# A change to a kernel

A Trainium2 kernel in raw Bass. Each change is traced through the code before it is run; then its result is given, and at the end why.

## The inputs

From the reference program:

~~~python
D_MODEL = 1024
BATCH = 1
SEQ = 1024
DEPTH = 2
CTX_LEN = 256
GRID_W = 64
F32 = jnp.float32
GLA_HEADS = 4
GLA_DK = 64
GLA_DV = 64
GLA_GATE_RANK = 16
GLA_GATE_NORM = 16.0
GLA_CHUNK = 64
DIFF_HEADS = 4
DIFF_DH = 32
DIFF_DV = 2 * DIFF_DH
SWA_HEADS = 8
SWA_KV_HEADS = 2
SWA_Q_PER_KV = SWA_HEADS // SWA_KV_HEADS
SWA_DH = 64
WINDOW = 128
BLOCK = 128
ROPE_BASE = 10000.0
GLA_QK_W = GLA_HEADS * GLA_DK
GLA_V_W = GLA_HEADS * GLA_DV
DIFF_QK_W = DIFF_HEADS * 2 * DIFF_DH
DIFF_V_W = DIFF_HEADS * DIFF_DV
SWA_Q_W = SWA_HEADS * SWA_DH
SWA_KV_W = SWA_KV_HEADS * SWA_DH
IN_SPLITS = (GLA_QK_W, GLA_QK_W, GLA_V_W, GLA_V_W, GLA_GATE_RANK, GLA_GATE_RANK,
             DIFF_QK_W, DIFF_QK_W, DIFF_V_W, SWA_Q_W, SWA_KV_W, SWA_KV_W)
IN_WIDTH = 2 * GLA_QK_W + 2 * GLA_V_W + 2 * GLA_GATE_RANK + 2 * DIFF_QK_W + DIFF_V_W + SWA_Q_W + 2 * SWA_KV_W
MIX_WIDTH = GLA_V_W + DIFF_V_W + SWA_Q_W
FFN_HIDDEN = ((8 * D_MODEL // 3 + 255) // 256) * 256
def setup_inputs(seed: int = 0) -> dict:
    key = jax.random.key(seed)
    ks = jax.random.split(key, 20)
    D = D_MODEL
    def nrm(k, shape, s):
        return jax.random.normal(k, shape, F32) * s
    return {
        'x': nrm(ks[0], (BATCH, SEQ, D), 1.0),
        'c': nrm(ks[1], (BATCH, D), 1.0),
        'ctx': nrm(ks[2], (BATCH, CTX_LEN, D), 1.0),
        'c_ctx': nrm(ks[3], (D,), 1.0),
        'w_ada': nrm(ks[4], (DEPTH, D, 6 * D), 0.5 * D ** -0.5),
        'b_ada': nrm(ks[5], (DEPTH, 6 * D), 0.02),
        'w_in': nrm(ks[6], (DEPTH, D, IN_WIDTH), D ** -0.5),
        'w_gla_gate': nrm(ks[7], (DEPTH, 2, GLA_GATE_RANK, GLA_QK_W), GLA_GATE_RANK ** -0.5),
        'b_gla_gate': nrm(ks[8], (DEPTH, 2, GLA_QK_W), 0.1),
        'gla_norm_g': 1.0 + nrm(ks[9], (DEPTH, GLA_DV), 0.02),
        'diff_lambda': nrm(ks[10], (DEPTH, 4, DIFF_DH), 0.1),
        'diff_norm_g': 1.0 + nrm(ks[11], (DEPTH, DIFF_DV), 0.02),
        'swa_sink': nrm(ks[12], (DEPTH, SWA_HEADS), 0.5),
        'w_out': nrm(ks[13], (DEPTH, MIX_WIDTH, D), MIX_WIDTH ** -0.5 * DN_BETA),
        'ln_g': 1.0 + nrm(ks[14], (DEPTH, 2, D), 0.02),
        'ln_b': nrm(ks[15], (DEPTH, 2, D), 0.02),
        'w_ffn_gate': nrm(ks[16], (DEPTH, D, FFN_HIDDEN), D ** -0.5),
        'w_ffn_up': nrm(ks[17], (DEPTH, D, FFN_HIDDEN), D ** -0.5),
        'w_ffn_down': nrm(ks[18], (DEPTH, FFN_HIDDEN, D), FFN_HIDDEN ** -0.5 * DN_BETA),
    }
def setup_inputs(seed=0):
    import zlib
    import numpy as np
    out = dict(_drawn_inputs(seed))
    spreads = {}
    factors = {'ctx': 5.035,
     'b_ada': 4.993,
     'w_gla_gate': 7.588,
     'b_gla_gate': 8.0,
     'gla_norm_g': 51.24,
     'diff_lambda': 8.0,
     'diff_norm_g': 44.266,
     'swa_sink': 200.0}
    for name, (base, spread) in spreads.items():
        noise = np.random.default_rng([zlib.crc32(name.encode()), seed]).standard_normal(out[name].shape)
        drawn = base * np.exp(spread * noise) if base else spread * noise
        out[name] = __import__('jax').numpy.asarray(drawn.astype(out[name].dtype))
    for name, factor in factors.items():
        out[name] = (out[name] * factor).astype(out[name].dtype)
    return out
~~~

## The kernel

This version passes the check below. Parts that the changes do not touch are left out, as marked.

~~~python
import math
from contextlib import ExitStack
import concourse.bass as bass
import concourse.mybir as mybir
F32 = mybir.dt.float32
F32R = mybir.dt.float32r
I32 = mybir.dt.int32
ALU = mybir.AluOpType
ACT = mybir.ActivationFunctionType
AX = mybir.AxisListType
P = 128
LAYERS = 2
D = 1024
KT = D // P
N_CTX, N_LAT = 256, 1024
T = N_CTX + N_LAT
CTX_TILES, LAT_TILES = N_CTX // P, N_LAT // P
TILES = CTX_TILES + LAT_TILES
BANK = 512
# ... lines 20 to 23 left out
FFN_GROUPS = FFN_TILES // 2
# ... lines 25 to 40 left out
DIFF_HEADS, DIFF_DH = 4, 32
SWA_HEADS, SWA_Q_PER_KV, SWA_DH = 8, 4, 64
SWA_KEYS = N_CTX + 3 * P
# ... lines 44 to 58 left out
        self.r, self.units, self.before = r, units, before
# ... lines 60 to 62 left out
def staggered(eng, first, end, units, lag, step, inline=1):
    inline = min(inline, end - first)
    for i in range(first, first + inline):
        for r in range(units):
            step(i, r, Live(r, units, (i - first) * units))
    if end > first + inline:
        with eng.Fori(first + inline, end) as i:
            for r in range(units):
                step(i, r, Live(r, units, None))
    for r in range(units, units + lag):
        step(end - 1, r, Live(r, units, (end - 1 - first) * units))
def allocators(nc, ctx, phase):
    def sb(name, shape, dt=F32):
        return ctx.enter_context(nc.sbuf_tensor(name, shape, dt))
    def ps(name, shape):
        return ctx.enter_context(nc.psum_tensor(name, shape, F32))
    def sem(name):
        return nc.alloc_semaphore(phase + name)
# ... lines 81 to 86 left out
    sb, _, sem = allocators(nc, ctx, f"in_w{layer}_")
    nm = f"in_w{layer}_"
# ... lines 89 to 98 left out
def first_norm(nc, t, res):
    with nc.cleanup_on_exit(), ExitStack() as ctx:
        sb, ps, sem = allocators(nc, ctx, "first_")
        uhi, ulo, ident, silu_c, weights = res["uhi"], res["ulo"], res["ident"], res["silu_c"], res["in_weights"]
        MOD_CHUNKS = 4
        WR = 3
        TURNS = 3
        GROUPS = [range(0, 4), range(4, 8), range(8, TILES)]
# ... lines 107 to 116 left out
        mv = sb("first_mv", [P, TILES, 2])
        sd = sb("first_sd", [P, TILES])
        rstd = sb("first_rstd", [P, TILES])
        nmu = sb("first_nmu", [P, TILES])
        eps = sb("first_eps", [P, 1])
        TR = ps("first_tr", [P, TURNS, 2, BANK])
# ... lines 123 to 128 left out
        st_done, mv_done, sd_done, rs_done, nm_done = sem("st_done"), sem("mv_done"), sem("sd_done"), sem("rs_done"), sem("nm_done")
# ... lines 130 to 250 left out
        def _(dve):
            def statistics(i):
                dve.wait_ge(h_in[i], 16)
                for half in range(2):
                    dve.bn_stats(stats[:, i, half, :], h[:, i, half * BANK:(half + 1) * BANK]).then_inc(st_done, 1)
                dve.wait_ge(st_done, 2 * i + 2)
                dve.bn_aggr(mv[:, i, :], stats[:, i, :, :]).then_inc(mv_done, 1)
# ... lines 258 to 284 left out
def norm_tiles(nc, t, res, kind, layer, tiles, last):
    with nc.cleanup_on_exit(), ExitStack() as ctx:
        sb, ps, sem = allocators(nc, ctx, f"norm_{kind}{layer}_")
        nm = f"norm_{kind}{layer}_"
        post = kind != "input"
        attn = kind == "attention"
        modulated = not last
        PROD = 1
        SUM = 2
        NEXT = 3 if post else 1
        SPLIT = NEXT + 1
        first_pair, end_pair = tiles[0] // 2, tiles[-1] // 2 + 1
        streams = [0, 1] if tiles[0] == 0 else [1]
        next_mod = {"input": (layer, 0, 1), "attention": (layer, 3, 4), "ffn": (layer + 1, 0, 1)}[kind]
        gate_at = 2 if attn else 5
# ... lines 300 to 306 stand in the diff
        lnb = sb(nm + "lnb", [P, D]) if post else None
        shift = sb(nm + "shift", [P, 2, KT])
        scale = sb(nm + "scale", [P, 2, KT])
        stats = sb(nm + "stats", [P, 2, 2, 2, 6])
        mv = sb(nm + "mv", [P, 2, 2, 2])
        sd = sb(nm + "sd", [P, 2, 2])
        rstd = sb(nm + "rstd", [P, 2, 2])
        nmu = sb(nm + "nmu", [P, 2, 2])
        eps = sb(nm + "eps", [P, 1])
        if attn:
# ... lines 317 to 321 left out
            Y = ps(nm + "y", [P, 2, D])
            staging = [h[:, 0, :], h[:, 1, :], x[:, 0, :], x[:, 1, :]]
            NS = len(staging)
        TR = ps(nm + "tr", [P, 2, KT, P])
# ... lines 326 to 338 left out
        const_in, eps_set, one_plus = sem("const_in"), sem("eps_set"), sem("one_plus")
# ... lines 340 to 344 left out
        gated, summed = sem("gated"), sem("summed")
        st_done, mv_done, sd_done, rs_done, nm_done, normed = (
            [sem(n + str(j)) for j in range(2)] for n in ("st_done", "mv_done", "sd_done", "rs_done", "nm_done", "normed"))
        centered, h_done = sem("centered"), sem("h_done")
        turned, u_done, u_hi, u_lo = sem("turned"), sem("u_done"), sem("u_hi"), sem("u_lo")
        h_out = [sem(f"h_out{s}") for s in range(2)]
        block = ctx.enter_context(nc.Block())
        const_loads = 16 * ((2 * len(streams) if modulated else 0) + (2 + len(streams) if post else 0))
        def count(i, u):
            return (i - first_pair) * 2 + u + 1
# ... lines 355 to 368 left out
        def src_rows(i, s):
            if kind == "input" or (attn and layer == 0):
                return t["ctx"][s * P:(s + 1) * P, :] if stream(i, s) == 0 else t["x"][bass.ds(i * 2 * P + (s * P - N_CTX), P), :]
            return t["h_mid" if not attn else "h_next"][bass.ds(i * 2 * P + s * P, P), :]
        def dst_rows(i, u):
            if last:
                return t["out"][bass.ds(i * 2 * P + (u * P - N_CTX), P), :]
# ... lines 376 to 382 stand in the diff
        def _(sp):
            def mixed_columns(sp, i, s):
                sp.dma_start(mix[:, 0, :, :], t["mix"].rearrange("(k p) n -> p k n", p=P)[:, :, bass.ds(i * 2 * P + s * P, P)]).then_inc(mix_in, 16)
            if attn:
                mixed_columns(sp, first_pair, 0)
# ... lines 388 to 391 left out
            def step(i, r, live):
# ... lines 393 to 398 left out
                if has_chunk(i, r - MUL, live, MUL):
                    u = r - MUL
                    l, cols = chunk(i, u)
                    bias = t["b_ada"][l:l + 1, cols].to_broadcast([2, BANK])
                    if not isinstance(i, int) or chunk_count(i, u) > 2:
                        wait_apart(sp, row_done, chunk_count(i, u) - 2, sp_passed)
                    sp.dma_start(aB[:, u % 2, :], bias).then_inc(bias_in[u % 2], 16)
                if live(0):
                    s = r % 2
                    if attn and not first_tile(i, r):
                        wait_count(sp, mix_lo, count(i, r) - 1)
                        mixed_columns(sp, i, s)
# ... lines 411 to 417 stand in the diff
                if has_chunk(i, r - BIAS, live, BIAS):
                    u = r - BIAS
                    l, cols = chunk(i, u)
                    rows = t["mod"][l, :, cols]
                    wait_apart(sp, row_done, chunk_count(i, u), sp_passed)
                    sp.dma_start(rows, aR[:, u % 2, :]).then_inc(row_out[u % 2], 16)
            stagger(sp, step)
            if chunked:
                for s in range(2):
# ... lines 427 to 433 stand in the diff
                if attn and live(PROD):
                    u, s = r - PROD, (r - PROD) % 2
                    pe.wait_ge(mix_lo, count(i, u))
                    wait_count(pe, gated, count(i, u) - 2)
                    first = first_tile(i, u)
                    order = [(k, half) for k in range(KT) for half in range(2)] if first else [(k, half) for half in range(2) for k in range(KT)]
                    for k, half in order:
                        if first:
                            pe.wait_ge(wo_lo, k + 1)
                        cols = slice(half * BANK, (half + 1) * BANK)
# ... lines 444 to 446 left out
                if has_chunk(i, r - MUL, live, MUL):
                    u = r - MUL
                    s = u % 2
                    pe.wait_ge(ada_in[s], 16 * (chunk_slot_count(i, u) + 1))
                    wait_count(pe, row_done, chunk_count(i, u) - 2)
# ... lines 452 to 458 stand in the diff
                    wait_count(pe, u_done, count(i, u) - 2)
                    for k in range(KT):
                        mm = pe.transpose(TR[:, s, k, :], x[:, s, k * P:(k + 1) * P], ident[:, :])
                    mm.then_inc(turned, 1)
            if modulated:
                stagger(pe, step)
        @block.vector
        def _(dve):
            if attn:
# ... lines 468 to 473 left out
            def statistics(i, u, j, src):
                s = u % 2
                for half in range(2):
                    dve.bn_stats(stats[:, s, j, half, :], src[:, s, half * BANK:(half + 1) * BANK]).then_inc(st_done[j], 1)
                wait_apart(dve, st_done[j], 2 * count(i, u), passed)
                dve.bn_aggr(mv[:, s, j, :], stats[:, s, j, :, :]).then_inc(mv_done[j], 1)
            def inverse(i, u, j):
                s = u % 2
                dve.wait_ge(sd_done[j], count(i, u))
                dve.reciprocal(rstd[:, s, j:j + 1], sd[:, s, j:j + 1]).then_inc(rs_done[j], 1)
                dve.wait_ge(rs_done[j], count(i, u))
            def normalizers(i, u, j):
                s = u % 2
# ... lines 487 to 493 stand in the diff
                    wait_count(dve, h_out[s], 16 * slot_count(i, u))
                    if modulated:
                        wait_count(dve, normed[1], count(i, u) - 2)
                    if attn:
                        dve.wait_ge(y_done, count(i, u))
                        y = Y[:, s, :]
                    else:
                        y = res["y"][:, bass.ds(i * 2 + u, 1), :].rearrange("p a b -> p (a b)")
                    dve.tensor_tensor(h[:, s, :], y, gate[:, stream(i, u), :], ALU.mult).then_inc(gated, 1)
# ... lines 503 to 517 stand in the diff
                    statistics(i, u, 1, h)
                if not post and live(SPLIT):
                    u, s = r - SPLIT, (r - SPLIT) % 2
                    dve.wait_ge(u_done, count(i, u))
                    dve.tensor_copy(uhi[:, :, bass.ds(i * 2 * P + u * P, P)], x[:, s, :].rearrange("p (k n) -> p k n", k=KT)).then_inc(u_hi, 1)
                if not post and live(NEXT):
                    normalizers(i, r - NEXT, 1)
# ... lines 525 to 533 left out
        def _(act):
# ... lines 535 to 542 left out
            if modulated:
                act.wait_ge(one_plus, 1)
            def deviation(i, u, j):
                s = u % 2
                act.wait_ge(mv_done[j], count(i, u))
                act.activation(sd[:, s, j:j + 1], mv[:, s, j, 1:2], ACT.Sqrt, bias=eps[:, 0:1]).then_inc(sd_done[j], 1)
            def normalize(i, u):
                s = u % 2
                act.wait_ge(nm_done[1], count(i, u))
# ... lines 552 to 578 stand in the diff
                    normalize(i, r - NEXT)
            stagger(act, step)
        @block.gpsimd
        def _(pool):
            pool.memset(eps[:, :], EPS).then_inc(eps_set, 1)
            for st in streams:
                if modulated:
                    for dst, at in ((shift, next_mod[1]), (scale, next_mod[2])):
                        pool.dma_start(dst[:, st, :], t["mod"][next_mod[0], 1 - st, at * D:(at + 1) * D].rearrange("(k p) -> p k", p=P)).then_inc(const_in, 16)
                if post:
                    pool.dma_start(gate[:, st, :], t["mod"][layer, 1 - st:2 - st, gate_at * D:(gate_at + 1) * D].to_broadcast([P, D])).then_inc(const_in, 16)
            if post:
                pool.dma_start(lng[:, :], t["ln_g"][layer, ln_at:ln_at + 1, :].to_broadcast([P, D])).then_inc(const_in, 16)
                pool.dma_start(lnb[:, :], t["ln_b"][layer, ln_at:ln_at + 1, :].to_broadcast([P, D])).then_inc(const_in, 16)
            if not post:
                pool.wait_ge(const_in, const_loads)
            def step(i, r, live):
                if attn and live(0):
# ... lines 597 to 603 stand in the diff
                    pool.tensor_tensor(ulo[:, :, at], x[:, s, :].rearrange("p (k n) -> p k n", k=KT), uhi[:, :, at].bitcast(F32), ALU.subtract).then_inc(u_lo, 1)
            stagger(pool, step)
def input_projection(nc, t, res, layer, begun):
    with nc.cleanup_on_exit(), ExitStack() as ctx:
        sb, ps, sem = allocators(nc, ctx, f"in{layer}_")
        nm = f"in{layer}_"
        uhi, ulo = res["uhi"], res["ulo"]
# ... lines 611 to 622 left out
        gate = sb(nm + "gate", [P, 2, 2, BANK])
# ... lines 624 to 854 left out
    sb, _, sem = allocators(nc, ctx, f"early{layer}_")
    nm = f"early{layer}_"
# ... lines 857 to 869 left out
def gated_linear_attention(nc, t, res, layer, tiles):
    with nc.cleanup_on_exit(), ExitStack() as ctx:
        sb, ps, sem = allocators(nc, ctx, f"gla{layer}_")
        nm = f"gla{layer}_"
        ident = res["ident"]
        H, STEPS, RING = 4, 5, 3
# ... lines 876 to 902 left out
        eps = sb(nm + "eps", [P, 1])
# ... lines 904 to 947 left out
        at = {name: n for n, name in enumerate(order)}
# ... lines 949 to 1392 left out
    sb, _, sem = allocators(nc, ctx, f"local{layer}_")
    nm = f"local{layer}_"
# ... lines 1395 to 1398 left out
        "bias": sb(nm + "bias", [P, 3, SWA_KEYS]),
# ... lines 1400 to 1411 left out
    for half in range(2):
# ... lines 1413 to 1417 left out
def sliding_window_attention(nc, t, res, layer, tiles):
    with nc.cleanup_on_exit(), ExitStack() as ctx:
        sb, ps, sem = allocators(nc, ctx, f"swa{layer}_")
        nm = f"swa{layer}_"
        ident = res["ident"]
        H, J = SWA_HEADS, SWA_Q_PER_KV
        LAG, RING, PTS = 2, 3, 9
        VT = TILES + 1
        scale = SWA_DH ** -0.5
# ... lines 1427 to 1431 left out
        khh, kll, qhl, bias, vT, sink = (local[n] for n in ("khh", "kll", "qhl", "bias", "vT", "sink"))
# ... lines 1433 to 1439 left out
        den2 = sb(nm + "den2", [P, RING, J])
        rden = sb(nm + "rden", [P, RING, J])
# ... lines 1442 to 1448 stand in the diff
        cs = sb(nm + "ada_c", [P, KT, 32])
        SC = ps(nm + "scores", [P, 2, 2 * BANK])
        TR = ps(nm + "tr", [P, 2, BANK])
# ... lines 1452 to 1534 left out
        def _(pe):
# ... lines 1536 to 1570 left out
            def weigh(b, c):
                last = c == key_tiles[2 * b] - 1
# ... lines 1573 to 1725 left out
def differential_attention(nc, t, res, layer, tiles):
    with nc.cleanup_on_exit(), ExitStack() as ctx:
        sb, ps, sem = allocators(nc, ctx, f"diff{layer}_")
        nm = f"diff{layer}_"
        ident = res["ident"]
        H = DIFF_HEADS
# ... lines 1732 to 1734 left out
        scale = DIFF_DH ** -0.5
        first_pair, end_pair = tiles[0] // 2, tiles[-1] // 2 + 1
# ... lines 1737 to 1767 left out
        TR = ps(nm + "tr", [P, 2, BANK])
        const_in, v_in = sem("const_in"), sem("v_in")
# ... lines 1770 to 1895 left out
        def _(act):
            act.dma_start(vT[:, :, :], t["proj"][T_DV * P:(T_DV + 2) * P, 0:T].rearrange("(i p) n -> p i n", p=P)).then_inc(v_in, 16)
            def step(i, r, live):
# ... lines 1899 to 1935 left out
        def _(pool):
# ... lines 1937 to 1940 left out
            def step(i, r, live):
# ... lines 1942 to 1955 left out
        def _(dve):
# ... lines 1957 to 1973 left out
            def step(i, r, live):
                if live(0):
                    maximum(i, r, 0)
                if live(1):
                    u, b = r - 1, (r - 1) % 2
                    at = (tile_of(i, u), slice(u % H, u % H + 1))
# ... lines 1980 to 1984 left out
                if live(WEIGH):
# ... lines 1986 to 1988 left out
                    at = bass.ds(i * 2 * P + u // H * P, P)
# ... lines 1990 to 2012 left out
def swiglu(nc, t, res, layer, last):
    with nc.cleanup_on_exit(), ExitStack() as ctx:
        sb, ps, sem = allocators(nc, ctx, f"ffn{layer}_")
        nm = f"ffn{layer}_"
        uhi, ulo, Y, ident = res["uhi"], res["ulo"], res["y"], res["ident"]
        G = FFN_GROUPS
# ... lines 2019 to 2028 left out
        raw = sb(nm + "raw", [P, 2, D])
        whi = sb(nm + "whi", [P, 3, D], F32R)
        wlo = sb(nm + "wlo", [P, 3, D], F32R)
        sg = sb(nm + "silu", [P, 2, BANK])
        hhi = sb(nm + "hhi", [P, HS, WIDTH], F32R)
        hlo = sb(nm + "hlo", [P, HS, WIDTH], F32R)
        hres = sb(nm + "hres", [P, D])
# ... lines 2036 to 2042 stand in the diff
        mv = sb(nm + "mv", [P, 2, 2])
        sd = sb(nm + "sd", [P, 2])
        rstd = sb(nm + "rstd", [P, 2])
        nmu = sb(nm + "nmu", [P, 1])
        eps = sb(nm + "eps", [P, 1])
        GT = ps(nm + "gate", [P, 2, BANK])
        UP = ps(nm + "up", [P, 2, BANK])
        ACC = ps(nm + "acc", [P, 2, BANK])
        TR = ps(nm + "tr", [P, KT, P])
# ... lines 2052 to 2055 left out
        const_in, gate_in, h_in, h_out = sem("const_in"), sem("gate_in"), sem("h_in"), sem("h_out")
        left_in = [sem(f"left_in{m}") for m in range(4)]
        eps_set, one_plus = sem("eps_set"), sem("one_plus")
        gated, summed, centered, h_done = sem("gated"), sem("summed"), sem("centered"), sem("h_done")
# ... lines 2060 to 2067 stand in the diff
        def stream(k):
            return 0 if all_tiles[k] < CTX_TILES else 1
        def x_of(k):
            return xs[(k - NT) % 2] if k >= NT else x
        def turned_of(k):
            return turns[(k - NT) % 2] if k >= NT else TR
        def chunks_of(q, f):
            whole = passes[q // G]
# ... lines 2076 to 2107 left out
        def _(sp):
# ... lines 2109 to 2114 left out
            def load_residual(k):
                if k:
                    sp.wait_ge(summed, k)
                tt = all_tiles[k]
                if k == 0 or stream(k) != stream(k - 1):
                    sp.dma_start(gate[:, :], t["mod"][layer, 1 - stream(k):2 - stream(k), 5 * D:6 * D].to_broadcast([P, D])).then_inc(gate_in, 16)
                sp.dma_start(hres[:, :], t["h_mid"][tt * P:(tt + 1) * P, :]).then_inc(h_in, 16)
            def store(k):
                tt = all_tiles[k]
# ... lines 2124 to 2134 stand in the diff
                if q - 1 - G in group_of:
                    store(norm_tile(q - 1))
# ... lines 2137 to 2142 left out
            load_weight(Q - 1, DOWN[1])
            sp.wait_ge(w_ready, Q * 6)
# ... lines 2145 to 2150 stand in the diff
            sp.wait_ge(h_out, 16 * (NT + NL))
        @block.scalar
        def _(act):
# ... lines 2154 to 2172 left out
            def deviation(k, j):
                act.wait_ge(mv_done[j], k + 1)
                if k:
                    act.wait_ge(rs_done[j], k)
                act.activation(sd[:, j:j + 1], mv[:, j, 1:2], ACT.Sqrt, bias=eps[:, 0:1]).then_inc(sd_done[j], 1)
            def normalize(k):
# ... lines 2179 to 2184 stand in the diff
                for i in range(KT):
# ... lines 2186 to 2192 stand in the diff
                k = norm_tile(q)
                turning = k is not None and not last
# ... lines 2195 to 2200 stand in the diff
                    deviation(k, 1)
                    normalize(k)
                split(q, GATE[1])
# ... lines 2204 to 2209 stand in the diff
                    modulate(k)
                silu(q, 1)
# ... lines 2212 to 2215 left out
            def high_part(k):
                at = slice(all_tiles[k] * P, (all_tiles[k] + 1) * P)
# ... lines 2218 to 2232 left out
        def _(pool):
            pool.memset(eps[:, :], EPS).then_inc(eps_set, 1)
            if not last:
# ... lines 2236 to 2243 stand in the diff
                pool.tensor_tensor(wlo[:, w % 3, :], raw[:, w % 2, :], whi[:, w % 3, :].bitcast(F32), ALU.subtract).then_inc(w_ready, 1)
            def hidden(q, f):
                for c, (t0, tn) in enumerate(chunks_of(q, f)):
# ... lines 2247 to 2250 left out
                    pool.tensor_tensor(hlo[:, s, columns(q, f, c)], sg[:, n % 2, 0:tn], hhi[:, s, columns(q, f, c)].bitcast(F32), ALU.subtract).then_inc(hid_ready, 1)
            def low_part(k):
                at = slice(all_tiles[k] * P, (all_tiles[k] + 1) * P)
                pool.wait_ge(u_hi, k + 1)
                pool.tensor_tensor(ulo[:, :, at], x_of(k)[:, :].rearrange("p (k n) -> p k n", k=KT), uhi[:, :, at].bitcast(F32), ALU.subtract).then_inc(u_lo, 1)
# ... lines 2256 to 2261 stand in the diff
                    split(q - 1, DOWN[1])
                split(q, GATE[1])
# ... lines 2264 to 2271 left out
            if not last:
                for m in range(NL):
                    low_part(NT + m)
        @block.tensor
# ... lines 2276 to 2281 stand in the diff
                    mm = pe.transpose(turned_of(k)[:, i, :], x_of(k)[:, i * P:(i + 1) * P], ident[:, :])
                mm.then_inc(turned, 1)
# ... lines 2284 to 2296 left out
            def down(q):
                pe.wait_ge(w_ready, weight(q, DOWN[1]) + 1)
                for n, (c, tt, at) in enumerate(tiles_of(q)):
                    pe.wait_ge(hid_ready, unit(q, 1, c) + 1)
                    for half in range(2):
                        y = y_count(q, n, half)
                        if y > 2:
                            pe.wait_ge(y_added, y - 2)
                        cols, rows = slice(half * BANK, (half + 1) * BANK), slice(at, at + P)
                        for f in range(2):
                            s, w = hidden_slot(q, f), weight(q, DOWN[f]) % 3
# ... lines 2308 to 2317 stand in the diff
            down(Q - 1)
            if not last:
# ... lines 2320 to 2323 left out
        def _(dve):
            def statistics(k, j):
                y = Y[:, all_tiles[k], :]
                for half in range(2):
                    dve.bn_stats(stats[:, j, half, :], y[:, half * BANK:(half + 1) * BANK]).then_inc(st_done[j], 1)
                dve.wait_ge(st_done[j], 2 * (k + 1))
                dve.bn_aggr(mv[:, j, :], stats[:, j, :, :]).then_inc(mv_done[j], 1)
            def inverse(k, j):
                dve.wait_ge(sd_done[j], k + 1)
                if j == 1 and k:
                    dve.wait_ge(normed, k)
                dve.reciprocal(rstd[:, j:j + 1], sd[:, j:j + 1]).then_inc(rs_done[j], 1)
                dve.wait_ge(rs_done[j], k + 1)
# ... lines 2337 to 2339 left out
            def residual(k):
# ... lines 2341 to 2343 left out
                dve.tensor_tensor(y, y, gate[:, :], ALU.mult).then_inc(gated, 1)
# ... lines 2345 to 2349 left out
                dve.scalar_tensor_tensor(y, hres[:, :] if k < NT else residuals[k - NT], ALPHA, y, ALU.mult, ALU.add).then_inc(summed, 1)
                dve.wait_ge(summed, k + 1)
# ... lines 2352 to 2358 stand in the diff
                dve.wait_ge(centered, k + 1)
                dve.scalar_tensor_tensor(y, y, rstd[:, 0:1], lnb[:, :], ALU.mult, ALU.add).then_inc(h_done, 1)
                if not last:
                    dve.wait_ge(h_done, k + 1)
                    statistics(k, 1)
            def high_part(k):
                at = slice(all_tiles[k] * P, (all_tiles[k] + 1) * P)
# ... lines 2366 to 2373 left out
            def accumulate(q, n):
                tt = tiles_of(q)[n][1]
                for half in range(2):
                    cols = slice(half * BANK, (half + 1) * BANK)
                    dve.wait_ge(y_done, y_count(q, n, half))
                    if q % G == 0:
                        dve.tensor_copy(Y[:, tt, cols], ACC[:, half, :]).then_inc(y_added, 1)
                    else:
# ... lines 2382 to 2392 stand in the diff
                    residual(k)
                    shifted(k)
                    if not last:
# ... lines 2396 to 2410 left out
def build(nc, t):
    with ExitStack() as outer:
        outer.enter_context(nc.allow_non_contiguous_dma(reason="columns of modulation and gate biases: a few KB"))
        ident = outer.enter_context(nc.sbuf_tensor("ident", [P, P], F32))
        res = {"ident": ident, "silu_c": outer.enter_context(nc.sbuf_tensor("silu_c", [P, KT, 2], F32))}
# ... lines 2416 to 2422 left out
        def operand(ctx, name):
            res["uhi"] = ctx.enter_context(nc.sbuf_tensor(name + "_uhi", [P, KT, T], F32R))
            res["ulo"] = ctx.enter_context(nc.sbuf_tensor(name + "_ulo", [P, KT, T], F32R))
        everything = list(range(TILES))
        for layer in range(LAYERS):
            last = layer == LAYERS - 1
            tiles = everything[CTX_TILES:] if last else everything
# ... lines 2430 to 2436 left out
            with nc.cleanup_on_exit(), ExitStack() as early:
                res["early"] = early_buffers(nc, early, layer)
                gated_linear_attention(nc, t, res, layer, tiles)
                with nc.cleanup_on_exit(), ExitStack() as local:
                    res["local"] = local_buffers(nc, local, layer)
                    differential_attention(nc, t, res, layer, tiles)
# ... lines 2443 to 2450 stand in the diff
                    with nc.cleanup_on_exit(), ExitStack() as inner:
                        res["in_weights"] = projection_weights(nc, inner, layer + 1)
                        input_projection(nc, t, res, layer + 1, False)
def constants():
    import numpy as np
    f = np.float32
    out = {"ident": np.eye(P, dtype=f)}
# ... lines 2458 to 2465 left out
    for which, dim in enumerate((DIFF_DH, SWA_DH)):
# ... lines 2467 to 2486 left out
    bias = np.zeros((3, P, SWA_KEYS), f)
# ... lines 2488 to 2494 left out
def kernel(x, c, ctx, c_ctx, w_ada, b_ada, w_in, w_gla_gate, b_gla_gate, gla_norm_g, diff_lambda,
# ... lines 2496 to 2502 left out
    at = np.cumsum([0, 256, 256, 256, 256, 16, 16, 256, 256, 256, 512, 128, 128])
# ... lines 2504 to 2535 left out
~~~

## The check

Each version is built for the chip and then run in the instruction-level simulator with its race detector on. The run must end, and the outputs must be finite and agree with the reference within bounds. A version can fail by a data race, a semaphore race, a deadlock, NaN or inf, wrong values, a read of memory that it has not written, or a refusal by the build. The simulator fills memory that was never written with NaN and refuses most reads of bytes that still belong to an earlier tile. The race detector takes semaphore waits and drains, with what follows from them, as order. Queue order serves between TensorE's matmuls and transposes, except in the row-tile case below; on another engine it does not order a compute instruction's write after an earlier compute instruction's read, whatever the distance. It also counts as data races, when nothing orders them, two engines on one PSUM bank and 32-partition quadrant, reads included; two matmuls from different row tiles of one tiling mode into one bank and quadrant; and two Pool instructions in which different Q7 cores both read or both write the same 16 partitions, the cores being counted from each operand's start partition. A wait on an engine's compute instruction covers its earlier compute instructions. Most reads of SBUF or PSUM bytes last written under another tensor's name are refused, padding included.

## Change 1, to the kernel above

~~~diff
--- before.py
+++ after.py
@@ -300,7 +300,7 @@
         ln_at = 0 if attn else 1
         uhi, ulo, ident = res["uhi"], res["ulo"], res["ident"]
         hres = sb(nm + "hres", [P, 2, D]) if post else res["inputs"]["hres"]
-        h = sb(nm + "h", [P, 2, D]) if post else hres
+        h = res["late_h"] if attn else sb(nm + "h", [P, 2, D]) if post else hres
         x = sb(nm + "x", [P, 2, D]) if modulated else None
         gate = sb(nm + "gate", [P, 2, D]) if post else None
         lng = sb(nm + "lng", [P, D]) if post else None
@@ -376,7 +376,9 @@
             return t["h_mid" if attn else "h_next"][bass.ds(i * 2 * P + u * P, P), :]
         def stagger(eng, step):
             back = SPLIT if modulated else NEXT
-            staggered(eng, first_pair, end_pair, 2, back, step, inline=(back + 1) // 2 + (1 if len(streams) == 2 else 0))
+            staggered(eng, first_pair, end_pair, 2, back, step, inline=end_pair - first_pair)
+        def late(i, u):
+            return attn and i == end_pair - 1 and u >= 0
         def first_tile(i, u):
             return isinstance(i, int) and i == first_pair and u == 0
         @block.sync
@@ -411,7 +413,7 @@
                     if post or not isinstance(i, int) or count(i, r) > 2:
                         wait_count(sp, summed if post else normed[1], count(i, r) - 2)
                         sp.dma_start(hres[:, s, :], src_rows(i, s)).then_inc(h_in[s], 16)
-                if post and live(NEXT):
+                if post and live(NEXT) and not late(i, r - NEXT):
                     u = r - NEXT
                     sp.wait_ge(h_done, count(i, u))
                     sp.dma_start(dst_rows(i, u), h[:, u % 2, :]).then_inc(h_out[u % 2], 16)
@@ -427,7 +429,7 @@
                     sp.wait_ge(row_out[s], 16 * (end_pair - first_chunks))
             if post:
                 for s in range(2):
-                    sp.wait_ge(h_out[s], 16 * (end_pair - first_pair))
+                    sp.wait_ge(h_out[s], 16 * (end_pair - first_pair - (1 if attn else 0)))
         @block.tensor
         def _(pe):
             def step(i, r, live):
@@ -452,7 +454,7 @@
                     for k in range(KT):
                         mm = pe.matmul(acc[0:2, s, :], res["silu_c"][:, k, :], aW[:, s, k, :], start=(k == 0), stop=(k == KT - 1))
                     mm.then_inc(product_done, 1)
-                if live(NEXT):
+                if live(NEXT) and not late(i, r - NEXT):
                     u = r - NEXT
                     s = u % 2
                     pe.wait_ge(normed[1], count(i, u))
@@ -487,7 +489,7 @@
                 inverse(i, u, j)
                 dve.scalar_tensor_tensor(nmu[:, s, j:j + 1], mv[:, s, j, 0:1], -1.0, rstd[:, s, j:j + 1], ALU.mult, ALU.mult).then_inc(nm_done[j], 1)
             def step(i, r, live):
-                if post and live(NEXT):
+                if post and live(NEXT) and not late(i, r - NEXT):
                     normalizers(i, r - NEXT, 1)
                 if post and live(SUM):
                     u, s = r - SUM, (r - SUM) % 2
@@ -503,15 +505,16 @@
                     dve.wait_ge(gated, count(i, u))
                     dve.wait_ge(h_in[s], 16 * (slot_count(i, u) + 1))
                     dve.scalar_tensor_tensor(h[:, s, :], hres[:, s, :], ALPHA, h[:, s, :], ALU.mult, ALU.add).then_inc(summed, 1)
-                    dve.wait_ge(summed, count(i, u))
-                    statistics(i, u, 0, h)
-                    dve.wait_ge(mv_done[0], count(i, u))
-                    dve.scalar_tensor_tensor(h[:, s, :], h[:, s, :], mv[:, s, 0, 0:1], lng[:, :], ALU.subtract, ALU.mult).then_inc(centered, 1)
-                    inverse(i, u, 0)
-                    dve.wait_ge(centered, count(i, u))
-                    dve.scalar_tensor_tensor(h[:, s, :], h[:, s, :], rstd[:, s, 0:1], lnb[:, :], ALU.mult, ALU.add).then_inc(h_done, 1)
-                    dve.wait_ge(h_done, count(i, u))
-                    statistics(i, u, 1, h)
+                    if not late(i, u):
+                        dve.wait_ge(summed, count(i, u))
+                        statistics(i, u, 0, h)
+                        dve.wait_ge(mv_done[0], count(i, u))
+                        dve.scalar_tensor_tensor(h[:, s, :], h[:, s, :], mv[:, s, 0, 0:1], lng[:, :], ALU.subtract, ALU.mult).then_inc(centered, 1)
+                        inverse(i, u, 0)
+                        dve.wait_ge(centered, count(i, u))
+                        dve.scalar_tensor_tensor(h[:, s, :], h[:, s, :], rstd[:, s, 0:1], lnb[:, :], ALU.mult, ALU.add).then_inc(h_done, 1)
+                        dve.wait_ge(h_done, count(i, u))
+                        statistics(i, u, 1, h)
                 if not post and live(NEXT):
                     u = r - NEXT
                     dve.wait_ge(h_in[u % 2], 16 * (slot_count(i, u) + 1))
@@ -552,27 +555,27 @@
                 wait_count(act, u_lo, count(i, u) - 2)
                 act.activation(x[:, s, :], h[:, s, :], ACT.Identity, scale=rstd[:, s, 1:2], bias=nmu[:, s, 1:2]).then_inc(normed[1], 1)
             def step(i, r, live):
-                if post and live(NEXT):
+                if post and live(NEXT) and not late(i, r - NEXT):
                     normalize(i, r - NEXT)
                 if attn and live(0) and not first_tile(i, r):
                     s = r % 2
                     act.wait_ge(mix_in, 16 * count(i, r))
                     wait_count(act, y_done, count(i, r) - 2)
                     act.copy(mhi[:, s, :, :], mix[:, 0, :, :]).then_inc(mix_hi, 1)
-                if live(SPLIT):
+                if live(SPLIT) and not late(i, r - SPLIT):
                     u, s = r - SPLIT, (r - SPLIT) % 2
                     act.wait_ge(turned, count(i, u))
                     for k in range(KT):
                         m = act.activation(x[:, s, k * P:(k + 1) * P], TR[:, s, k, :], ACT.Identity,
                                            scale=scale[:, stream(i, u), k:k + 1], bias=shift[:, stream(i, u), k:k + 1])
                     m.then_inc(u_done, 1)
-                if post and live(SUM):
+                if post and live(SUM) and not late(i, r - SUM):
                     deviation(i, r - SUM, 0)
-                if post and live(SPLIT):
+                if post and live(SPLIT) and not late(i, r - SPLIT):
                     u, s = r - SPLIT, (r - SPLIT) % 2
                     act.wait_ge(u_done, count(i, u))
                     act.copy(uhi[:, :, bass.ds(i * 2 * P + u * P, P)], x[:, s, :].rearrange("p (k n) -> p k n", k=KT)).then_inc(u_hi, 1)
-                if post and live(SUM):
+                if post and live(SUM) and not late(i, r - SUM):
                     deviation(i, r - SUM, 1)
                 if not post and live(NEXT):
                     deviation(i, r - NEXT, 1)
@@ -597,7 +600,7 @@
                     s = r % 2
                     pool.wait_ge(mix_hi, count(i, r))
                     pool.tensor_tensor(mlo[:, s, :, :], mix[:, 0, :, :], mhi[:, s, :, :].bitcast(F32), ALU.subtract).then_inc(mix_lo, 1)
-                if modulated and live(SPLIT):
+                if modulated and live(SPLIT) and not late(i, r - SPLIT):
                     u, s = r - SPLIT, (r - SPLIT) % 2
                     at = bass.ds(i * 2 * P + u * P, P)
                     pool.wait_ge(u_hi, count(i, u))
@@ -1442,7 +1445,7 @@
         pr = sb(nm + "p", [P, RING, J, SWA_KEYS])
         pT = sb(nm + "pT", [P, PTS, BANK])
         oT = sb(nm + "oT", [P, 2, BANK])
-        AR = 4
+        AR = 3
         W = sb(nm + "ada_w", [P, AR, KT, BANK])
         B = sb(nm + "ada_b", [P, AR, P])
         R = sb(nm + "ada_rows", [P, AR, P])
@@ -2036,7 +2039,16 @@
         gate = sb(nm + "mod_gate", [P, D])
         lng = sb(nm + "lng", [P, D])
         lnb = sb(nm + "lnb", [P, D])
-        x = None if last else sb(nm + "x", [P, D])
+        x = sb(nm + "x", [P, D])
+        late_h, late_tiles = res["late_h"], list(range(TILES - 2, TILES))
+        late_lng, late_lnb = gate, hres
+        late_shift = sb(nm + "late_shift", [P, KT])
+        late_scale = sb(nm + "late_scale", [P, KT])
+        late_stats = sb(nm + "late_stats", [P, 2, 2, 6])
+        late_mean = sb(nm + "late_mean", [P, 2, 2])
+        late_sd = sb(nm + "late_sd", [P, 2])
+        late_rstd = sb(nm + "late_rstd", [P, 2])
+        late_nmu = sb(nm + "late_nmu", [P, 1])
         shift = sb(nm + "shift", [P, 2, KT])
         scale = sb(nm + "scale", [P, 2, KT])
         stats = sb(nm + "stats", [P, 2, 2, 6])
@@ -2060,8 +2072,13 @@
         st_done, mv_done, sd_done, rs_done = ([sem(n + str(j)) for j in range(2)] for n in ("st_done", "mv_done", "sd_done", "rs_done"))
         nm_done, normed = sem("nm_done"), sem("normed")
         turned, u_done, u_hi, u_lo = sem("turned"), sem("u_done"), sem("u_hi"), sem("u_lo")
+        late_in, late_plus, late_stats_done, late_mean_done, late_sd_done, late_rs_done = (
+            sem("late_in"), sem("late_plus"), sem("late_stats_done"), sem("late_mean_done"), sem("late_sd_done"), sem("late_rs_done"))
+        late_centered, late_done, late_nm_done, late_normed, late_turned = (
+            sem("late_centered"), sem("late_done"), sem("late_nm_done"), sem("late_normed"), sem("late_turned"))
+        ln_in, late_u, late_hi, late_lo, late_out = sem("ln_in"), sem("late_u"), sem("late_hi"), sem("late_lo"), sem("late_out")
         block = ctx.enter_context(nc.Block())
-        const_loads = 16 * ((0 if last else 4) + 2)
+        LATE = len(late_tiles)
         xs = [x, hres]
         turns = [TR[:, :, :], GT[:, :, :].rearrange("p a (k n) -> p (a k) n", n=P)]
         residuals = [raw[:, 0, :], raw[:, 1, :], whi[:, 0, :].bitcast(F32), wlo[:, 0, :].bitcast(F32)]
@@ -2124,11 +2141,25 @@
                 sp.wait_ge(h_done, k + 1)
                 rows = t["out"][(tt - CTX_TILES) * P:(tt - CTX_TILES + 1) * P, :] if last else t["h_next"][tt * P:(tt + 1) * P, :]
                 sp.dma_start(rows, Y[:, tt, :]).then_inc(h_out, 16)
+            def load_late_constants():
+                for dst, at in ((late_shift, 3), (late_scale, 4)):
+                    sp.dma_start(dst[:, :], t["mod"][layer, 0, at * D:(at + 1) * D].rearrange("(k p) -> p k", p=P)).then_inc(late_in, 16)
+                sp.dma_start(late_lng[:, :], t["ln_g"][layer, 0:1, :].to_broadcast([P, D])).then_inc(late_in, 16)
+                sp.dma_start(late_lnb[:, :], t["ln_b"][layer, 0:1, :].to_broadcast([P, D])).then_inc(late_in, 16)
+            def store_late(k):
+                sp.wait_ge(late_done, k + 1)
+                sp.dma_start(t["h_mid"][late_tiles[k] * P:(late_tiles[k] + 1) * P, :], late_h[:, k, :]).then_inc(late_out, 16)
             for q in range(Q):
-                if q == 1:
+                if 0 < q <= LATE:
+                    store_late(q - 1)
+                if q == LATE + 1:
                     load_residual(0)
+                    sp.dma_start(lng[:, :], t["ln_g"][layer, 1:2, :].to_broadcast([P, D])).then_inc(ln_in, 16)
+                    sp.dma_start(lnb[:, :], t["ln_b"][layer, 1:2, :].to_broadcast([P, D])).then_inc(ln_in, 16)
                 load_weight(q, GATE[0])
                 load_weight(q, UPPER[0])
+                if q == 0:
+                    load_late_constants()
                 if q:
                     load_weight(q - 1, DOWN[0])
                     load_weight(q - 1, DOWN[1])
@@ -2145,6 +2176,8 @@
             for m in range(NL):
                 if m == 2:
                     sp.wait_ge(up_done, last_unit(Q - 1, 1) + 1)
+                if m == 0:
+                    sp.wait_ge(late_out, 16 * LATE)
                 sp.dma_start(residuals[m], t["h_mid"][left_tiles[m] * P:(left_tiles[m] + 1) * P, :]).then_inc(left_in[m], 16)
             for m in range(NL):
                 store(NT + m)
@@ -2179,6 +2212,8 @@
                 act.wait_ge(nm_done, k + 1)
                 if k:
                     act.wait_ge(u_lo, k if k <= NT else k - 1)
+                else:
+                    act.wait_ge(late_lo, LATE)
                 act.activation(x_of(k)[:, :], Y[:, all_tiles[k], :], ACT.Identity, scale=rstd[:, 1:2], bias=nmu[:, 0:1]).then_inc(normed, 1)
             def modulate(k):
                 act.wait_ge(turned, k + 1)
@@ -2186,7 +2221,27 @@
                     m = act.activation(x_of(k)[:, i * P:(i + 1) * P], turned_of(k)[:, i, :], ACT.Identity,
                                        scale=scale[:, stream(k), i:i + 1], bias=shift[:, stream(k), i:i + 1])
                 m.then_inc(u_done, 1)
+            def late_deviation(k, j):
+                act.wait_ge(late_mean_done, 2 * k + j + 1)
+                if k:
+                    act.wait_ge(late_rs_done, 2 * (k - 1) + j + 1)
+                act.activation(late_sd[:, j:j + 1], late_mean[:, j, 1:2], ACT.Sqrt, bias=eps[:, 0:1]).then_inc(late_sd_done, 1)
+            def late_normalize(k):
+                act.wait_ge(late_nm_done, k + 1)
+                if k:
+                    act.wait_ge(late_lo, k)
+                act.activation(x[:, :], late_h[:, k, :], ACT.Identity, scale=late_rstd[:, 1:2], bias=late_nmu[:, 0:1]).then_inc(late_normed, 1)
+            def late_modulate(k):
+                act.wait_ge(late_plus, 1)
+                act.wait_ge(late_turned, k + 1)
+                for i in range(KT):
+                    m = act.activation(x[:, i * P:(i + 1) * P], TR[:, i, :], ACT.Identity, scale=late_scale[:, i:i + 1], bias=late_shift[:, i:i + 1])
+                m.then_inc(late_u, 1)
+                at = slice(late_tiles[k] * P, (late_tiles[k] + 1) * P)
+                act.wait_ge(late_u, k + 1)
+                act.copy(uhi[:, :, at], x[:, :].rearrange("p (k n) -> p k n", k=KT)).then_inc(late_hi, 1)
             act.wait_ge(eps_set, 1)
+            late_deviation(0, 0)
             split(0, GATE[0])
             split(0, UPPER[0])
             for q in range(Q):
@@ -2195,6 +2250,11 @@
                 silu(q, 0)
                 if q:
                     split(q - 1, DOWN[1])
+                if q < LATE:
+                    if q:
+                        late_deviation(q, 0)
+                    late_deviation(q, 1)
+                    late_normalize(q)
                 if k is not None:
                     deviation(k, 0)
                 if turning:
@@ -2204,6 +2264,8 @@
                 split(q, UPPER[1])
                 if q + 1 < Q:
                     split(q + 1, GATE[0])
+                if q < LATE:
+                    late_modulate(q)
                 if turning:
                     if k == 0:
                         act.wait_ge(one_plus, 1)
@@ -2236,8 +2298,10 @@
                 for st in range(2):
                     for dst, at in ((shift, 0), (scale, 1)):
                         pool.dma_start(dst[:, st, :], t["mod"][layer + 1, 1 - st, at * D:(at + 1) * D].rearrange("(k p) -> p k", p=P)).then_inc(const_in, 16)
-            pool.dma_start(lng[:, :], t["ln_g"][layer, 1:2, :].to_broadcast([P, D])).then_inc(const_in, 16)
-            pool.dma_start(lnb[:, :], t["ln_b"][layer, 1:2, :].to_broadcast([P, D])).then_inc(const_in, 16)
+            def late_low_part(k):
+                at = slice(late_tiles[k] * P, (late_tiles[k] + 1) * P)
+                pool.wait_ge(late_hi, k + 1)
+                pool.tensor_tensor(ulo[:, :, at], x[:, :].rearrange("p (k n) -> p k n", k=KT), uhi[:, :, at].bitcast(F32), ALU.subtract).then_inc(late_lo, 1)
             def split(q, j):
                 w = weight(q, j)
                 pool.wait_ge(w_hi, w + 1)
@@ -2256,6 +2320,8 @@
             split(0, GATE[0])
             split(0, UPPER[0])
             for q in range(Q):
+                if 0 < q <= LATE:
+                    late_low_part(q - 1)
                 if not last and norm_tile(q - 1) is not None:
                     low_part(norm_tile(q - 1))
                 if q:
@@ -2276,6 +2342,8 @@
         def _(pe):
             def turn(k):
                 pe.wait_ge(normed, k + 1)
+                if k == 0:
+                    pe.wait_ge(late_u, LATE)
                 if k > NT:
                     pe.wait_ge(u_done, k - 1)
                 for i in range(KT):
@@ -2308,10 +2376,21 @@
                             mm = product(pe, ACC[:, half, :], hhi[:, s, rows], hlo[:, s, rows],
                                          whi[:, w, cols], wlo[:, w, cols], f == 0, f == 1)
                         mm.then_inc(y_done, 1)
+            def late_turn(k):
+                pe.wait_ge(late_normed, k + 1)
+                if k:
+                    pe.wait_ge(late_u, k)
+                for i in range(KT):
+                    mm = pe.transpose(TR[:, i, :], x[:, i * P:(i + 1) * P], ident[:, :])
+                mm.then_inc(late_turned, 1)
             for q in range(Q):
+                if q == G:
+                    pe.wait_ge(late_lo, LATE)
                 gate_and_up(q, 0)
                 if q:
                     down(q - 1)
+                if q < LATE:
+                    late_turn(q)
                 if norm_tile(q) is not None and not last:
                     turn(norm_tile(q))
                 gate_and_up(q, 1)
@@ -2352,7 +2431,7 @@
                 statistics(k, 0)
             def shifted(k):
                 y = Y[:, all_tiles[k], :]
-                dve.wait_ge(const_in, const_loads)
+                dve.wait_ge(ln_in, 32)
                 dve.wait_ge(mv_done[0], k + 1)
                 dve.scalar_tensor_tensor(y, y, mv[:, 0, 0:1], lng[:, :], ALU.subtract, ALU.mult).then_inc(centered, 1)
                 inverse(k, 0)
@@ -2382,11 +2461,38 @@
                         if n == 0 and half == 0:
                             dve.wait_ge(y_added, y_group(q - 1))
                         dve.tensor_tensor(Y[:, tt, cols], ACC[:, half, :], Y[:, tt, cols], ALU.add).then_inc(y_added, 1)
-            if not last:
-                dve.wait_ge(const_in, const_loads)
-                dve.tensor_scalar(scale[:, :, :], scale[:, :, :], 1.0, None, ALU.add).then_inc(one_plus, 1)
+            def late_statistics(k, j):
+                for half in range(2):
+                    dve.bn_stats(late_stats[:, j, half, :], late_h[:, k, half * BANK:(half + 1) * BANK]).then_inc(late_stats_done, 1)
+                dve.wait_ge(late_stats_done, 4 * k + 2 * j + 2)
+                dve.bn_aggr(late_mean[:, j, :], late_stats[:, j, :, :]).then_inc(late_mean_done, 1)
+            def late_inverse(k, j):
+                dve.wait_ge(late_sd_done, 2 * k + j + 1)
+                if k and j:
+                    dve.wait_ge(late_normed, k)
+                dve.reciprocal(late_rstd[:, j:j + 1], late_sd[:, j:j + 1]).then_inc(late_rs_done, 1)
+                dve.wait_ge(late_rs_done, 2 * k + j + 1)
+            def late_norm(k):
+                late_statistics(k, 0)
+                if k == 0:
+                    dve.wait_ge(late_in, 64)
+                    dve.tensor_scalar(late_scale[:, :], late_scale[:, :], 1.0, None, ALU.add).then_inc(late_plus, 1)
+                dve.wait_ge(late_mean_done, 2 * k + 1)
+                dve.scalar_tensor_tensor(late_h[:, k, :], late_h[:, k, :], late_mean[:, 0, 0:1], late_lng[:, :], ALU.subtract, ALU.mult).then_inc(late_centered, 1)
+                late_inverse(k, 0)
+                dve.wait_ge(late_centered, k + 1)
+                dve.scalar_tensor_tensor(late_h[:, k, :], late_h[:, k, :], late_rstd[:, 0:1], late_lnb[:, :], ALU.mult, ALU.add).then_inc(late_done, 1)
+                dve.wait_ge(late_done, k + 1)
+                late_statistics(k, 1)
+                late_inverse(k, 1)
+                dve.scalar_tensor_tensor(late_nmu[:, 0:1], late_mean[:, 1, 0:1], -1.0, late_rstd[:, 1:2], ALU.mult, ALU.mult).then_inc(late_nm_done, 1)
             for q in range(Q):
                 k = norm_tile(q)
+                if q < LATE:
+                    late_norm(q)
+                if q == LATE and not last:
+                    dve.wait_ge(const_in, 64)
+                    dve.tensor_scalar(scale[:, :, :], scale[:, :, :], 1.0, None, ALU.add).then_inc(one_plus, 1)
                 if not last and norm_tile(q - 1) is not None:
                     high_part(norm_tile(q - 1))
                 if k is not None:
@@ -2443,8 +2549,9 @@
                     sliding_window_attention(nc, t, res, layer, tiles)
             with ExitStack() as ctx:
                 operand(ctx, f"second{layer}")
-                norm_tiles(nc, t, res, "attention", layer, tiles, False)
                 with ExitStack() as inner:
+                    res["late_h"] = inner.enter_context(nc.sbuf_tensor(f"late{layer}_h", [P, 2, D], F32))
+                    norm_tiles(nc, t, res, "attention", layer, tiles, False)
                     res["y"] = inner.enter_context(nc.sbuf_tensor(f"y{layer}", [P, TILES, D], F32))
                     swiglu(nc, t, res, layer, last)
                 if not last:
~~~

### Trace

**Step 1, the hunks.**
- `norm_tiles` buffers: in attention, `h` becomes `res["late_h"]`, same [P, 2, D] shape.
- `stagger`: every pair is inline. `late(i, u)` marks the last pair.
- SP, PE, DVE, ACT and Pool of `norm_tiles`: store, transpose, normalization, modulation and split are skipped for the last pair. The final `h_out` wait is lowered by one per slot.
- `sliding_window_attention`: `AR` goes from 4 to 3.
- `swiglu` buffers: `x` always exists; small `late_*` tensors are added; `late_lng` is `gate` and `late_lnb` is `hres`; 16 semaphores are added. `const_loads` goes, and `lng`/`lnb` move to SP under `ln_in`.
- SP: late constants, two late stores, `load_residual(0)` moved to q = 3, a `late_out` wait.
- ACT, Pool, PE, DVE: the late chain at q = 0, 1, 2, and a gate at `q == G`.
- `build`: `late_h` outlives `norm_tiles`.

**Step 2, which tiles are late.** Layer 0 has pairs 0..4 and layer 1 has pairs 1..4, so pair 4 (tiles 8 and 9) is late in both. `late_tiles = list(range(TILES - 2, TILES))` is [8, 9]. Slot s is u, so `late_h[:, k, :]` holds tile 8 + k. At i = 4, r = 0, `r - NEXT` is -3, an earlier tile, and `u >= 0` keeps it normal. In the drain, r = 3 and 4 give u = 0 and 1 for NEXT, which are skipped. SPLIT at r = 4 and 5 is skipped likewise.

**Step 3, do waits in `norm_tiles` still count?** In layer 0, late counts are 9 and 10. DVE waits `normed[1]` at 7 and 8; eight normal tiles increment it. `h_out[s]` before the late write asks for the four earlier stores if `slot_count` is the pair offset (its line is left out); four occur. The end wait is `16 * (5 - 0 - 1)` = 64 and four stores give 64. In layer 1 it is 48, with three stores. `gated` and `summed` still run for late tiles, so the PE wait and the `hres` reload hold. `u_done`, `u_lo` and `turned` are only awaited by skipped consumers.

**Step 4, full unrolling.** Each i is now an int, a form already used for the first pairs and the drain. `has_chunk` and `wait_apart` are left out; the printed chunk lines accept ints.

**Step 5, DVE's late chain.** `late_stats_done` is awaited at 2, 4, 6, 8, the running totals. `late_mean_done` at ACT is 1, 2, 3, 4, in ACT's order (0,0), (0,1), (1,0), (1,1). `late_sd_done` at DVE and `late_rs_done` follow the same sequence.
Can the in-place write overtake the `bn_stats` read? `dve.wait_ge(late_stats_done, 4 * k + 2 * j + 2)` stands between them. The second in-place write follows `dve.wait_ge(late_centered, k + 1)`, and the second statistics follow `late_done`.

**Step 6, reuse at k = 1.** `late_mean[:, 0]` was read by ACT and by the centering, covered by `late_sd_done` 1 and `late_centered` 1. `late_mean[:, 1]` was also read by the k = 0 `late_nmu` instruction on DVE; DVE's wait for `late_done` 2 concerns a later DVE instruction and so covers that read. `late_sd` is rewritten after `late_rs_done`. `late_rstd[:, 1]` and `late_nmu` were read by `late_normalize(0)`; `dve.wait_ge(late_normed, k)` precedes both rewrites.

**Step 7, late constants.** Four SP loads of 16 match `dve.wait_ge(late_in, 64)`. Row 0 of `mod` is stream 1 and parts 3 and 4 match `next_mod["attention"]`. ACT's `late_plus` wait carries the loads to `late_shift`.
Can `load_residual(0)` overwrite `gate` or `hres` too early? At q = 2 SP waits `late_done` 2, completed by the instruction that reads `late_lnb`, itself behind `late_centered` 2. The q = 3 loads come later on SP. `ln_in` reaches 32 for `shifted`.

**Step 8, x and TR.** `late_normalize(k)` writes x, PE reads it after `late_normed`, ACT overwrites x after `late_turned`, copies after `late_u`, and Pool reads after `late_hi`. `late_normalize(1)` waits `late_lo` 1, which implies that copy. `late_turn(1)` waits `late_u` 1 before rewriting TR, so the PSUM page's rule of keeping engines apart by bank and quadrant is met. `turn(0)` waits `late_u` 2 and `normalize(0)` waits `late_lo` 2. PSUM is unchanged.

**Step 9, deadlock at q = 0.** DVE begins with `late_norm(0)`; ACT issues `late_deviation(0, 0)` before any split. SP loads two weights into the two `raw` slots, then the constants. DVE next needs `late_deviation(0, 1)`, behind `silu(0, 0)` on ACT. Does `silu(0, 0)` need DVE's product? The previous `residual`/`shifted` took the same position, ahead of the rest of DVE's trip, and waited on deviations behind `silu(q, 0)`. The first two units meet two fresh `sg` slots and two GT banks. A pass of three chunks would block, but four residual buffers suggest six tiles at most, two chunks. The `passes` lines are left out.
After that, ACT normalizes, PE turns after `gate_and_up(0, 0)`, and ACT modulates after splits whose ring slots that matmul group frees.

**Step 10, q = 1 and q = 2.** SP's `store_late(0)` needs `late_done` 1 only, which requires no q = 1 weight. DVE's `late_norm(1)` needs ACT after `silu(1, 0)`, fed by `gate_and_up(1, 0)`, before `down(0)`. `down(0)` may wait for `y_added`, which DVE supplies after `late_norm(1)`; nothing in `late_norm(1)` waits for `down(0)`. `late_turn(1)` follows `down(0)` and only needs `late_normed` 2 and `late_u` 1. Pool's `late_low_part(0)` opens its q = 1 and feeds `late_normalize(1)`. `store_late(1)` needs `late_done` 2, which precedes any need for q = 2 weights. No cycle appears.

**Step 11, first reads of the late columns.** `uhi` and `ulo` columns 1024..1279 are first filled here. `if q == G: pe.wait_ge(late_lo, LATE)` guards the second pass. This suffices if the first pass excludes tiles 8 and 9. Four leftover buffers and normalization starting only after q = G fit a last pass holding the last four tiles. In DRAM, the `late_out` wait at m = 0 precedes the leftover `h_mid` loads.

**Step 12, removed waits.** The removed DVE prologue returns at q = 2 with `const_in` 64, four Pool loads. The printed users of `const_loads` in `swiglu` are both replaced.

**Step 13, space and AR.** `swiglu` gains 8192 bytes for `late_h`, small tensors, and x in layer 1. HS and WIDTH are left out, so no total can be formed. The ring code behind `AR` is also left out; `W`, `B` and `R` shrink together.

**Step 14, weighing.** No printed line yields a fault. What remains is hidden: the pass split, the space, and `AR` users. The riskiest new access is PE's read of late operand columns, closed by `pe.wait_ge(late_lo, LATE)`; the reuse of `gate`/`hres` is closed by `store_late`'s wait. The forecast is a pass.

Verdict before the run: it passes the check (chance of passing: 77 in 100).

### Result

The version passed the check. It also gave the right result on a Trainium2 chip.

## Why change 1 passed

A near version failed with a semaphore race:

~~~text
SemaphoreRace: SP (I-11521) increments semaphore 112:ffn0_const_in from 64 to 80 and is not ordered after DVE (I-18493)'s wait for it >= 64, which can be met by Pool (I-12618) (incremented it to 16), Pool (I-12619) (incremented it to 32), Pool (I-12620) (incremented it to 48), Pool (I-12621) (incremented it to 64) and also by Pool (I-12619) (incremented it to 32), Pool (I-12620) (incremented it to 48), Pool (I-12621) (incremented it to 64) and this update: on hardware the wait may pass after either.
~~~

From that version to this one:

~~~diff
--- before.py
+++ after.py
@@ -2077,7 +2077,6 @@
         late_centered, late_done, late_nm_done, late_normed, late_turned = (
             sem("late_centered"), sem("late_done"), sem("late_nm_done"), sem("late_normed"), sem("late_turned"))
-        late_u, late_hi, late_lo, late_out = sem("late_u"), sem("late_hi"), sem("late_lo"), sem("late_out")
+        ln_in, late_u, late_hi, late_lo, late_out = sem("ln_in"), sem("late_u"), sem("late_hi"), sem("late_lo"), sem("late_out")
         block = ctx.enter_context(nc.Block())
-        const_loads = 16 * ((0 if last else 4) + 2)
         LATE = len(late_tiles)
         xs = [x, hres]
@@ -2156,6 +2155,6 @@
                 if q == LATE + 1:
                     load_residual(0)
-                    sp.dma_start(lng[:, :], t["ln_g"][layer, 1:2, :].to_broadcast([P, D])).then_inc(const_in, 16)
-                    sp.dma_start(lnb[:, :], t["ln_b"][layer, 1:2, :].to_broadcast([P, D])).then_inc(const_in, 16)
+                    sp.dma_start(lng[:, :], t["ln_g"][layer, 1:2, :].to_broadcast([P, D])).then_inc(ln_in, 16)
+                    sp.dma_start(lnb[:, :], t["ln_b"][layer, 1:2, :].to_broadcast([P, D])).then_inc(ln_in, 16)
                 load_weight(q, GATE[0])
                 load_weight(q, UPPER[0])
@@ -2433,5 +2432,5 @@
             def shifted(k):
                 y = Y[:, all_tiles[k], :]
-                dve.wait_ge(const_in, const_loads)
+                dve.wait_ge(ln_in, 32)
                 dve.wait_ge(mv_done[0], k + 1)
                 dve.scalar_tensor_tensor(y, y, mv[:, 0, 0:1], lng[:, :], ALU.subtract, ALU.mult).then_inc(centered, 1)
@@ -2493,5 +2492,5 @@
                     late_norm(q)
                 if q == LATE and not last:
-                    dve.wait_ge(const_in, const_loads - 32)
+                    dve.wait_ge(const_in, 64)
                     dve.tensor_scalar(scale[:, :, :], scale[:, :, :], 1.0, None, ALU.add).then_inc(one_plus, 1)
                 if not last and norm_tile(q - 1) is not None:
~~~

A place that did break in a near version was the split of the constant loads between two queues. In layer 0 Pool issues four `shift`/`scale` loads on `const_in`, and DVE waits `dve.wait_ge(const_in, 64)` at `q == LATE` before adding 1.0 to `scale`. SP issues the `lng`/`lnb` loads at `q == LATE + 1`. The latest printed wait on DVE that SP has passed by then is for `late_done` 2, which `late_norm(1)` signals before DVE reaches that wait, and the message confirms that SP's increment is not ordered after it.

The near version put SP's two loads on `const_in` as well, and DVE waited for `const_loads - 32`, that is 96 - 32 = 64. The message names this: SP takes `ffn0_const_in` from 64 to 80, and the wait can be met by four Pool increments or by three Pool increments plus SP's. A Pool load could then still be in flight when `scale` is read.

The passing version gives SP's loads `ln_in`, awaited as `dve.wait_ge(ln_in, 32)` in `shifted`. So 64 on `const_in` can only be Pool's four loads, and 32 on `ln_in` only SP's two. The message supplies the race rule. The DMA page supports it: DMAs sharing a semaphore can fill each other's count.

The trace in hindsight. Steps 7 and 12 counted the deciding waits: `ln_in` reaches 32 from two SP loads, and `const_in` 64 from four Pool loads. Neither asked why the two must be separate semaphores, and step 14 ranked the late operand columns as riskiest and named only the `gate`/`hres` reuse beside them, so the near version's danger went unnamed.

Steps 3 (`slot_count`), 4, 9 and 11 (the pass split) and 13 (space, users of `AR`) rested on left-out lines or guesses. The result settles for this check that the kernel fits, does not deadlock, and has no unguarded read of the late columns. The chip run gave the right result too.

To carry over. When constant loads move to another queue and one consumer now waits for only part of them, check that no load outside that part increments the same semaphore unless it is ordered after that wait or after the increments that the wait counts.
